# A change to a kernel

A Trainium2 kernel in raw Bass. Each change is traced through the code before it is run; then its result is given, and at the end why.

## The inputs

From the reference program:

~~~python
D_MODEL = 1024
BATCH = 1
SEQ = 256
DEPTH = 1
CHUNK = 64
D_POOL = D_MODEL // 2
POOL_WINDOWS = (2, 4, 8, 16)
POOL_GROUPS = len(POOL_WINDOWS)
POOL_GROUP_DIM = D_POOL // POOL_GROUPS
D_CONV = D_MODEL // 2
CONV_WIDTH = 3
D_IN = D_POOL + 3 * D_CONV + 2 * D_MODEL
N_KEYS = 128
N_EXPERTS = N_KEYS * N_KEYS
PEER_HEADS = 8
PEER_QUERY_DIM = 256
PEER_HALF = PEER_QUERY_DIM // 2
PEER_TOPK = 16
PEER_TOKEN_BLOCK = 128
RMS_EPS = 1e-6
DEPTH_2 = 2
N_A_LAYERS = DEPTH_2 // 2
N_B_LAYERS = DEPTH_2 - N_A_LAYERS
MEM_LEN = 256
MEM_HEADS = 4
MEM_HEAD_DIM = 64
MEM_W = MEM_HEADS * MEM_HEAD_DIM
MIX_W = D_MODEL
MAIN_W = MIX_W - MEM_W
GLA_HEADS = 4
GLA_DV = MAIN_W // GLA_HEADS
GLA_DK = GLA_DV // 2
GLA_RANK = 16
GLA_GATE_NORM = 16.0
GLA_CHUNK = 16
NSA_HEADS = 12
NSA_GROUPS = 4
NSA_HEAD_DIM = MAIN_W // NSA_HEADS
NSA_REP = NSA_HEADS // NSA_GROUPS
CMP_BLOCK = 32
CMP_STRIDE = 16
CMP_HIDDEN = 128
SEL_BLOCK = 64
SEL_TOPK = 16
WINDOW = 512
Q_BLOCK = 64
REL_BUCKETS = 32
def setup_inputs(seed=0):
    out = dict(first_inputs(seed))
    for name, value in second_inputs(seed + 1).items():
        if name != "x":
            out[name + "_2"] = value
    return out
def setup_inputs(seed=0):
    import zlib
    import numpy as np
    out = dict(_drawn_inputs(seed))
    spreads = {}
    factors = {'pool_scale': 3.101,
     'norm_mix_2': 5.157,
     'norm_mem_2': 8.0,
     'norm_ffn_2': 4.96,
     'conv_b_2': 8.0,
     'gla_b_gate_2': 8.0,
     'gla_out_norm_2': 8.0,
     'kv_norm_2': 8.0,
     'cmp_pos_2': 20.031,
     'cmp_b1_2': 200.0,
     'cmp_b2_2': 200.0,
     'final_norm_2': 22.917,
     'rel_bias_2': 3.903}
    for name, (base, spread) in spreads.items():
        noise = np.random.default_rng([zlib.crc32(name.encode()), seed]).standard_normal(out[name].shape)
        drawn = base * np.exp(spread * noise) if base else spread * noise
        out[name] = jnp.asarray(drawn.astype(out[name].dtype))
    for name, factor in factors.items():
        out[name] = (out[name] * factor).astype(out[name].dtype)
    return out
~~~

## The kernel

This version passes the check below. Parts that the changes do not touch are left out, as marked.

~~~python
import concourse.bass as bass
from concourse import mybir
from contextlib import ExitStack
S = 256
D = 1024
KT = D // 128
TT = S // 128
HEADS, TOPK, NKEYS = 8, 16, 128
UNITS = TT * HEADS
NBUF = 8
DEEP = 4
PAIRS = TOPK // 2
# ... lines 13 to 17 left out
GH, DK, DV = 4, 96, 192
# ... lines 19 to 21 left out
ACT_, DVE_ = "act", "dve"
# ... lines 23 to 29 left out
for _name, _c, _w in STREAM:
    SLOT0[_name] = _n
    _n += _c
GROUPS = [("mean_x", 1, DVE_), ("wina", 4, ACT_), ("mean_mem", 1, DVE_), ("win", 12, ACT_), ("bias", 2, ACT_), ("poolmap", 2, ACT_), ("mix", 8, DVE_),
# ... lines 34 to 41 stand in the diff
          ("mean_f0", 1, DVE_), ("ffn0", PLAIN, DVE_), ("mean_kv", 1, DVE_), ("kvc", 2, ACT_), ("nsamq", 1, ACT_), ("nsagl", 1, ACT_),
          ("cmp_hid", 1, ACT_), ("nsaq0", 1, ACT_), ("cmp_out", 1, DVE_), ("nsaq1", 1, ACT_), ("nsaq2", 1, ACT_),
          ("kvs0", 1, ACT_), ("cmp_s", 1, DVE_), ("kvs1", 1, ACT_), ("kvs2", 1, ACT_), ("cmp_pT", 1, ACT_), ("kvs3", 1, ACT_),
          ("wout1", 4, DVE_), ("mean_f1", 1, DVE_), ("ffn1", PLAIN, DVE_), ("mean_out", 1, DVE_)]
GROUP0, TAKER, TAKEN = {}, [], []
for _name, _c, _e in GROUPS:
    GROUP0[_name] = len(TAKER)
# ... lines 49 to 56 left out
        elif _name in ("wqa", "wqb", "wqc", "wqd", "wout", "wout0", "wout1", "memkv", "kvc", "nsamq", "nsagl"):
            USED.append(("group", GROUP0[_name] + _s + 1))
        elif _name in ("nsaq", "kvs"):
# ... lines 60 to 68 left out
        elif _name in ("glalr", "glamq"):
# ... lines 70 to 94 left out
class Steps:
    def __init__(self, eng, sem):
        self.eng, self.sem, self.n, self.at = eng, sem, 0, None
    def __call__(self, ins):
        ins.then_inc(self.sem, 1)
        self.n += 1
    def join(self):
        self.eng.wait_ge(self.sem, self.n if self.at is None else self.at + (self.n - self.n0))
# ... lines 103 to 109 left out
def program(nc, a, out):
# ... lines 111 to 114 left out
    with ctx:
        def sb(name, shape, dt=f32):
            return ctx.enter_context(nc.sbuf_tensor(name, shape, dt))
        def sem(name):
            return ctx.enter_context(nc.semaphore(name))
        wring = sb("wring", [128, RING, SLOT])
        xT = sb("xT", [128, KT, S])
        hT = sb("hT", [128, KT, S])
        cst = sb("cst", [128, CST_W])
        prm = sb("prm", [128, PRM_W])
        memk = sb("memk", [128, 2, 2, S])
        memv = sb("memv", [128, 2, TT, 256])
# ... lines 127 to 132 stand in the diff
        def phase(at=0):
            free["at"] = at
        def take(*shape, rows=128):
# ... lines 136 to 149 left out
        def C(name, w, rows=128):
            return cst[0:rows, CST[name]:CST[name] + w]
        def P(name, i=0, w=1, rows=128):
            return prm[0:rows, PRM[name] + i:PRM[name] + i + w]
        ident = C("ident", 128)
# ... lines 155 to 157 left out
        memn = [take(KT, S), take(KT, S)]
# ... lines 159 to 176 left out
        diag = take(4, 2, 128)
# ... lines 178 to 193 left out
        gate = take(DEEP, 16)
        dot = take(DEEP, 16)
        act2 = take(2, 2)
# ... lines 197 to 202 stand in the diff
        gk = take(GH, S, rows=DK)
        gg = take(2 * GH, S, rows=DK)
        gmq = take(2, S)
        glr = take(S, rows=16)
# ... lines 207 to 225 left out
        sqF = take(KT, S)
# ... lines 227 to 241 left out
        sqE = take(KT, S)
# ... lines 243 to 279 left out
        bank = [ctx.enter_context(nc.psum_tensor(f"bank{b}", [128, 512], f32)) for b in range(4)]
        wide = ctx.enter_context(nc.psum_tensor("wide", [128, 4, 512], f32))
        x_in = [sem("x_in0"), sem("x_in1")]
        prm_in = sem("prm_in")
        loaded = sem("loaded")
        more_in = sem("more_in")
        late = sem("late")
        w_full = [sem(f"w_full{r}") for r in range(RING)]
        group_full = sem("group_full")
        freed = {ACT_: sem("freed_by_act"), DVE_: sem("freed_by_dve")}
        zeroed = sem("zeroed")
        fence = {e: sem(f"fence_{e}") for e in ("pool", "dve")}
        squared = sem("squared")
        rooted = sem("rooted")
        normed = sem("normed")
        gained, folded, scaled = sem("gained"), sem("squares_folded"), sem("scaled_by_rstd")
        sact, sdve = sem("act_steps"), sem("dve_steps")
        pool_done, conv_done = sem("pool_done"), sem("conv_done")
        mixed = sem("mixed")
        added = sem("added")
        h2_ready = sem("h2_ready")
        idx_ready, fs_ready, gexp_ready = sem("idx_ready"), sem("fs_ready"), sem("gexp_ready")
# ... lines 302 to 307 stand in the diff
        a_s, a_m, a_e, a_p, a_t, a_c, a_o, a_done = [sem(n) for n in (
            "att_scores", "att_max", "att_exp", "att_probs", "att_turned", "att_probsT", "att_sum", "att_out")]
        f_lin, f_conv, f_silu, f_hid, f_down, f_sum = [sem(n) for n in (
            "ffn_lin", "ffn_conv", "ffn_silu", "ffn_hidden", "ffn_down", "ffn_summed")]
        c_moved, c_b, c_v, c_e, c_x, c_p = [sem(n) for n in (
            "cmp_windows_moved", "cmp_hidden_bias", "cmp_values", "cmp_shifted", "cmp_exp", "cmp_probs")]
        n_s, n_m, n_e, n_p, n_t, n_c, n_o, n_done = [sem(n) for n in (
            "nsa_scores", "nsa_max", "nsa_exp", "nsa_probs", "nsa_turned", "nsa_probsT", "nsa_sum", "nsa_out")]
        w_sums, h_sums, prod, kept, joined = [sem(n) for n in (
            "weight_sums", "hidden_sums", "products", "products_kept", "products_joined")]
        stored = sem("stored")
# ... lines 319 to 331 left out
        def _(sp):
            for h in range(2):
                sp.dma_start(xT[:, 4 * h:4 * h + 4, :], a["xT"][:, 4 * h:4 * h + 4, :]).then_inc(x_in[h], 16)
                if h == 0:
                    sp.dma_start(cst[:], a["cst"]).then_inc(loaded, 16)
            for name, slots, width in STREAM:
# ... lines 338 to 343 stand in the diff
                        sp.wait_ge({"group": group_full, "down": f_down, "sum": f_sum}[kind], more + count)
                    sp.dma_start(wring[:, (n0 + s) % RING, 0:width], a[name][slot]).then_inc(w_full[(n0 + s) % RING], 16)
                rounds = (slots - RING) // RING if slots >= 3 * RING else 0
                for s in range(RING if rounds else 0):
                    load(s, s)
                    if name == "win" and s == 1:
                        sp.dma_start(prm[:], a["prm"]).then_inc(prm_in, 16)
                if name == "win":
                    sp.dma_start(memT, a["memT"]).then_inc(more_in, 16)
                    sp.dma_start(invcnt, a["invcnt"]).then_inc(more_in, 16)
# ... lines 354 to 361 left out
            for n in range(4):
                sp.wait_ge(normed, 8 * 10 + 2 * n + 2)
                sp.dma_start(out[:, 2 * n:2 * n + 2, :], hT[:, 2 * n:2 * n + 2, :]).then_inc(stored, 16)
            sp.wait_ge(stored, 64)
        @block.gpsimd
        def _(pool):
            def gather(u):
                pool.wait_ge(idx_ready, u + 1)
                pool.sem_inc(fence["pool"])
                for r in range(TOPK):
                    n = u * TOPK + r
                    if n >= NBUF:
                        pool.wait_ge(v_used, n - NBUF + 1)
# ... lines 375 to 378 left out
            def fold(sq_, before):
                for n in range(1, 4):
                    pool.wait_ge(squared, before + n + 1)
                    if n > 1:
                        pool.wait_ge(folded, fold.n)
                    nc.gpsimd.tensor_tensor(sq_[:, 0:2, :], sq_[:, 0:2, :], sq_[:, 2 * n:2 * n + 2, :], ALU.add).then_inc(folded, 1)
                    fold.n += 1
            fold.n = 0
            def weight_sums(layer, n):
# ... lines 388 to 396 left out
                TT_(s1, a21, a22, ALU.add).then_inc(w_sums, 1)
# ... lines 398 to 402 left out
            def hidden_sums(layer, norms):
                b11, b12, b21, b22 = [hT[:, 4 * kh:4 * kh + 4, 128 * t:128 * t + 128] for kh in range(2) for t in range(2)]
                t1, t2, t3, t4 = [hsum[:, q] for q in range(4)]
                pool.wait_ge(normed, norms)
# ... lines 407 to 418 left out
            rows = a["rows"].tensor
            pool.dma_start(onehots, a["onehot"]).then_inc(onehot_in, 16)
            fold(sq, 0)
            fold(sqm, 4)
            pool.wait_ge(freed[ACT_], TAKEN[GROUP0["bias"] + 1])
            pool.dma_start(a["rows"], tb).then_inc(bias_dram, 16)
            pool.dma_start(a["turned"],
                           tb[:, 512:896].unsqueeze(1).broadcast_to([12, 128, 384])).then_inc(bias_dram, 16)
            pool.wait_ge(bias_dram, 32)
            fold(sq, 8)
# ... lines 429 to 434 stand in the diff
            for n in range(LEVELS - 1):
                m = 1 << n
                pool.wait_ge(g_cs, 1 if m <= 8 else 2)
                if n >= 3:
                    pool.wait_ge(g_qk, n - 2)
                c = cs[0 if m <= 8 else 1].rearrange("p h (c j) -> p (h c) j", j=2 * m)
# ... lines 441 to 447 stand in the diff
            for i in range(6):
                pool.dma_start(biasC[15 * i:15 * i + 15], bass.AP(rows, ((i % 2) * 3 + i // 2) * 896, [[16, NC], [6 * 896, 2], [1, S]]))\
# ... lines 450 to 462 stand in the diff
            steps = Steps(act, sact)
            def copy(o, i, scale=1.0, func=ACT.Copy, bias=None):
                kw = {"bias": bias} if bias is not None else {}
                return nc.scalar.activation(o, i, func, scale=scale, **kw)
            def full(stage, i=0):
                act.wait_ge(group_full, GROUP0[stage] + i + 1)
                return bank[(GROUP0[stage] + i) % 4]
            def halves(b, rows=128):
                return b[0:rows, :].rearrange("p (a t) -> p a t", a=2)
            def square(o, i, wait, at):
                for n in range(4):
                    act.wait_ge(wait, at[n])
                    copy(o[:, 2 * n:2 * n + 2, :], i[:, 2 * n:2 * n + 2, :], func=ACT.Square).then_inc(squared, 1)
            def root(stage, i=0, rows=128, n=S):
                b = full(stage, i)[0:rows, 0:n]
                copy(b, b, func=ACT.Sqrt, bias=eps[0:rows]).then_inc(rooted, 1)
            act.preload_act_table(ACT.Sqrt)
            for n in range(4):
                act.wait_ge(x_in[n // 2], 16)
                copy(sq[:, 2 * n:2 * n + 2, :], xT[:, 2 * n:2 * n + 2, :], func=ACT.Square).then_inc(squared, 1)
            act.wait_ge(zeroed, 6)
            root("mean_x")
            square(sqm, memT, more_in, [32] * 4)
            for i in range(8):
                b = full("wina", i) if i < 4 else full("win", i - 4)
                if i < 2:
                    act.wait_ge(scaled, i + 1)
                if i == 0:
# ... lines 491 to 496 stand in the diff
                for s in range(4):
                    act.wait_ge(group_full, i * 4 + (GROUP0["win"] + s + 5))
                    copy(zg[:, bass.ds(i * 8 + 2 * s, 2), :], halves(bank[(GROUP0["win"] + s) % 4]),
                         func=ACT.Sigmoid).then_inc(freed[ACT_], 1)
            for i in range(2):
                n = 512 if i == 0 else 384
                copy(tb[:, 512 * i:512 * i + n], full("bias", i)[0:12, 0:n])\
# ... lines 504 to 512 left out
            def queries(i, b):
                copy(qTa[:, 2 * i:2 * i + 2, :], halves(b)).then_inc(freed[ACT_], 1)
            def exps(u):
                k = u % DEEP
                act.wait_ge(fs_ready, u + 1)
                nc.scalar.activation(gexp[:, k, :], fs[:, k, :], ACT.Exp, bias=negm[:, k:k + 1],
                                     accum_out=gsum[:, k:k + 1]).then_inc(gexp_ready, 1)
            def keep_scores(stage, i, t, c):
                u = t * HEADS + 2 * c
                copy(scores[:, u:u + 2, :], halves(full(stage, i))).then_inc(freed[ACT_], 1)
# ... lines 523 to 528 stand in the diff
                elif u == 1 and p == 1:
                    queries(6, full("wqd", 2))
                elif (u, p) in ((1, 7), (2, 1)):
                    c = 2 if u == 1 else 3
                    for t in range(TT):
                        keep_scores("scores_d", 2 * (c - 2) + t, t, c)
                elif u in (2, 3) and p == 5:
# ... lines 536 to 541 stand in the diff
            queries(1, full("wqb"))
            keep_head("scores_b", 1)
            exps(0)
            for i in range(2):
                queries(2 + i, full("wqc", i))
            exps(1)
            for t in range(TT):
                keep_scores("scores_c", t, t, 1)
            queries(4, full("wqd", 0))
            for u in range(UNITS):
# ... lines 552 to 557 stand in the diff
                    if n >= 4:
                        act.wait_ge(v_used, 2 * n - 6)
                    for e in range(2):
                        ins = copy(diag[:, n % 4, e, :], ident, scale=wv[:, k, 2 * p + e:2 * p + e + 1])
                    ins.then_inc(diags, 1)
                    if u == HEADS and p == 0:
                        act.wait_ge(v_used, HEADS * TOPK)
                        copy(peer_o[:, 0, 0:512], wide[:, 2, :]).then_inc(peer_out, 1)
# ... lines 566 to 577 stand in the diff
                E, _, m, s_, _, _, _ = job_bufs(layer)
                act.wait_ge(a_m, J + 1)
                for j in range(2):
                    src = wide[:, J % 2, j * S:(j + 1) * S]
# ... lines 582 to 586 left out
            def turned(J):
# ... lines 588 to 590 left out
                copy(Pt[:, J % 2], wide[:, 2, :].rearrange("p (a b) -> p a b", b=128)).then_inc(a_c, 1)
            def summed(J):
# ... lines 593 to 596 left out
                copy(mo[lo:lo + 64, h // 2, :], wide[lo:lo + 64, 3, 0:S]).then_inc(a_done, 1)
            def decay(n):
                act.wait_ge(g_dif, n + 1)
                steps(copy(dec[n % 3], dec[n % 3], func=ACT.Abs))
                steps.join()
                copy(dec[n % 3], dec[n % 3], func=ACT.Exp, scale=-1.0 / 16).then_inc(g_exp, 1)
            def keep_v(i):
                c, t = divmod(i, 2)
# ... lines 605 to 612 stand in the diff
                if h % 2:
# ... lines 614 to 619 stand in the diff
            steps.join()
            steps(copy(ge, ge, func=ACT.Exp, scale=-1.0))
            steps.join()
            copy(ge, ge, func=ACT.Ln, bias=1.0).then_inc(g_l, 1)
            copy(gq[:, 2:4, :], halves(full("gla_qk1", 0), DK), scale=float(DK) ** -0.5).then_inc(freed[ACT_], 1)
            copy(gk[:, 0:2, :], halves(full("gla_qk1", 1), DK)).then_inc(freed[ACT_], 1)
            for n in range(3):
                decay(n)
            copy(gk[:, 2:4, :], halves(full("gla_qk1", 2), DK)).then_inc(freed[ACT_], 1)
            keep_v(0)
            copy(gmq, halves(full("gla_mq")), scale=0.125).then_inc(freed[ACT_], 1)
# ... lines 631 to 652 left out
            for n in range(2):
                copy(sqC[0:DK, 4 * n:4 * n + 4, :], wide[0:DK, 2 * n:2 * n + 2, :].rearrange("p a (b t) -> p (a b) t", b=2),
                     func=ACT.Square).then_inc(g_sq, 1)
# ... lines 656 to 660 left out
            def ffn(stage, layer):
# ... lines 662 to 684 left out
                def keep_product(j):
# ... lines 686 to 689 left out
                    copy(p1s, bank[(g0 + 3) % 4][:, 0:128]).then_inc(kept, 1)
# ... lines 691 to 742 left out
            def keep_kv(i):
                copy(ksw[:, i] if i < 2 else vsw[:, i - 2], halves(full(f"kvs{i}"))).then_inc(freed[ACT_], 1)
# ... lines 745 to 751 left out
            def nsa_turned(J):
# ... lines 753 to 756 left out
                copy(nP[:, J % 2, 0:blocks, :], wide[:, 2, 0:blocks * 128].rearrange("p (a b) -> p a b", b=128)).then_inc(n_c, 1)
# ... lines 758 to 801 left out
        def _(dve):
            steps = Steps(dve, sdve)
            V = nc.vector
            def full(stage, i=0):
                dve.wait_ge(group_full, GROUP0[stage] + i + 1)
                return bank[(GROUP0[stage] + i) % 4]
            def halves(b, rows=128):
                return b[0:rows, :].rearrange("p (a t) -> p a t", a=2)
            def norm(stage, src, outs):
                b = full(stage)
                norm.n += 1
                dve.wait_ge(rooted, norm.n)
                steps(V.reciprocal(b[:, 0:S], b[:, 0:S]))
                steps.join()
                for dst, gain, col in outs:
                    for k in range(KT):
                        V.scalar_tensor_tensor(out=dst[:, k, :], in0=src[:, k, :], scalar=P(gain, col + k), in1=b[:, 0:S],
                                               op0=ALU.mult, op1=ALU.mult).then_inc(normed, 1)
                dve.drain().then_inc(freed[DVE_], 1)
            norm.n = 0
            def gain(dst, src, col, k):
                V.tensor_scalar(dst[:, k, :], src[:, k, :], col[:, k:k + 1], None, ALU.mult).then_inc(gained, 1)
            def inverse(stage):
                b = full(stage)
                norm.n += 1
                dve.wait_ge(rooted, norm.n)
                V.reciprocal(rstd[:], b[:, 0:S]).then_inc(freed[DVE_], 1)
                dve.wait_ge(freed[DVE_], TAKEN[GROUP0[stage]])
            def scale(stage, i=0):
                b = full(stage, i)
                V.tensor_tensor(halves(b), halves(b), rstd[:].unsqueeze(1).broadcast_to([128, 2, S]), ALU.mult).then_inc(scaled, 1)
            def finish(dst, src, col):
                for k in range(KT):
                    V.scalar_tensor_tensor(out=dst[:, k, :], in0=src[:, k, :], scalar=col[:, k:k + 1], in1=rstd[:],
                                           op0=ALU.mult, op1=ALU.mult).then_inc(normed, 1)
# ... lines 837 to 840 left out
            V.memset(eps[:], EPS).then_inc(zeroed, 1)
            dve.wait_ge(loaded, 16)
            for k in range(KT):
                dve.wait_ge(x_in[k // 4], 16)
                gain(xg0, xT, C("g_mix", 8), k)
            inverse("mean_x")
            scale("wina", 0)
            finish(hT, xT, C("g_mix", 8))
# ... lines 849 to 854 stand in the diff
            dve.wait_ge(more_in, 32)
            src = zp[0]
            for g in range(4):
                dst = zp[1 + g % 2]
                sh = 1 << g
                steps(V.tensor_tensor(dst[:, g:4, 16:16 + S], src[:, g:4, 16:16 + S], src[:, g:4, 16 - sh:16 - sh + S], ALU.add))
# ... lines 861 to 876 left out
            V.tensor_tensor(convT, cy, zc[:, 4:8, :], ALU.mult).then_inc(conv_done, 1)
            dve.wait_ge(freed[ACT_], TAKEN[GROUP0["poolmap"] + 1])
            dve.wait_ge(conv_done, 1)
            for m in range(KT):
# ... lines 881 to 883 left out
                V.tensor_tensor(mixtmp[:, m % 2], halves(b), zg.rearrange("p (g k) t -> p g k t", g=2)[:, :, m, :],
                                ALU.mult).then_inc(freed[DVE_], 1)
                dve.wait_ge(freed[DVE_], TAKEN[GROUP0["mix"] + m])
                V.tensor_tensor(mT[:, m, :], mixtmp[:, m % 2, 0, :], mixtmp[:, m % 2, 1, :], ALU.add).then_inc(mixed, 1)
            def add_groups(stage, dst, col):
                for i in range(4):
                    b = full(stage, i)
                    V.tensor_tensor(xT[:, 2 * i:2 * i + 2, :], halves(b), xT[:, 2 * i:2 * i + 2, :], ALU.add)\
                        .then_inc(added, 1)
                    add_groups.n += 1
                    dve.drain().then_inc(freed[DVE_], 1)
                    dve.wait_ge(added, add_groups.n)
# ... lines 896 to 900 left out
            V.tensor_tensor(qTa[:, 0:2, :], halves(full("wqa")), rstd[:].unsqueeze(1).broadcast_to([128, 2, S]), ALU.mult)\
                .then_inc(freed[DVE_], 1)
            finish(hT, xT, P("g_ffn", 0, 8))
            def join():
                steps.join()
                dve.sem_inc(fence["dve"])
            def select(u, step):
# ... lines 908 to 943 left out
                elif step == 7:
                    join()
                    steps(V.max_index(pos[:, 8:16], fs[:, k, 8:16], flat_w))
                    V.tensor_scalar(negm[:, k:k + 1], fs[:, k, 0:1], -1.0, None, ALU.mult).then_inc(fs_ready, 1)
# ... lines 948 to 964 left out
                elif step == 12:
                    join()
                    V.scalar_tensor_tensor(out=idx[:, u, :], in0=eij[:, 0, :], scalar=float(NKEYS), in1=eij[:, 1, :],
                                           op0=ALU.mult, op1=ALU.add).then_inc(idx_ready, 1)
            def weigh(u):
                k = u % DEEP
                for r in range(TOPK):
# ... lines 972 to 974 left out
                    V.tensor_tensor_reduce(out=G[:, n % NBUF, 0:D], in0=G[:, n % NBUF, 0:D],
                                           in1=wide[:, 0:2, :].rearrange("p a b -> p (a b)"),
                                           scale=1.0, scalar=0.0, op0=ALU.mult, op1=ALU.add,
                                           accum_out=dot[:, k, r:r + 1]).then_inc(dots, 1)
                    if r == 0:
                        dve.wait_ge(gexp_ready, u + 1)
                        steps(V.reciprocal(ginv[:, k:k + 1], gsum[:, k:k + 1]))
                        join()
                        steps(V.tensor_scalar(gate[:, k, :], gexp[:, k, :], ginv[:, k:k + 1], None, ALU.mult))
                    elif u + 2 < UNITS:
# ... lines 985 to 1008 stand in the diff
            dve.wait_ge(h2_ready, 1)
            for u in range(UNITS):
                if u == HEADS:
                    dve.wait_ge(h2_ready, 2)
# ... lines 1013 to 1022 stand in the diff
            steps.join()
            for n in range(2):
                V.tensor_tensor_scan(cs[n].rearrange("p h t -> p (h t)"), reset[:, n, :], xg.rearrange("p h t -> p (h t)"),
                                     0.0, ALU.mult, ALU.add).then_inc(g_cs, 1)
            def decayed(n):
                if n >= 2:
                    dve.wait_ge(group_full, GROUP0[f"gla_p{n - 1}"] + 2)
                elif n == 0:
                    dve.wait_ge(freed[ACT_], TAKEN[GROUP0["gla_qk1"] + 2])
                dve.wait_ge(g_exp, n + 1)
                V.tensor_tensor(qe[n % 2], gq, dec[n % 3], ALU.mult)
                V.tensor_tensor(ke[n % 2], gk, dec[n % 3], ALU.mult).then_inc(g_qk, 1)
            def keep_pairs(level):
                for t in range(TT if level < LEVELS - 1 else 1):
# ... lines 1037 to 1041 left out
                    else:
                        dve.wait_ge(freed[DVE_], TAKEN[GROUP0[f"gla_p{level - 1}"] + t])
                        ins = V.copy_predicated(pairs[:, t], lvmask[:, level - 1, :].bitcast(u32).unsqueeze(1).broadcast_to(
                            [128, GH, 128]), bv)
                    ins.then_inc(freed[DVE_], 1)
# ... lines 1047 to 1090 left out
            for h in range(GH):
                b = full("gla_ms", h // 2)
                if h % 2 == 0:
                    norm.n += 1
                    dve.wait_ge(rooted, norm.n)
# ... lines 1096 to 1099 left out
                if h % 2:
                    dve.drain().then_inc(freed[DVE_], 1)
# ... lines 1102 to 1148 left out
                    def join(o, product_, own, i, after=0):
                        dve.wait_ge(prod, n * 7 + (7 * m0 + product_))
                        if after:
                            dve.wait_ge(joined, n * 7 + (7 * m0 + after))
                        V.tensor_tensor(o, own, i, ALU.add).then_inc(joined, 1)
# ... lines 1154 to 1290 left out
        def _(pe):
            MM = nc.tensor.matmul
            def begin(stage, i=0):
                g = GROUP0[stage] + i
                if g >= 4:
                    pe.wait_ge(freed[TAKER[g - 4]], TAKEN[g - 4])
                return bank[g % 4]
            def slot(name, i):
                n = SLOT0[name] + i
                pe.wait_ge(w_full[n % RING], 16 * (n // RING + 1))
                return wring[:, n % RING, :]
            def mean(stage, src, before):
                b = begin(stage)
                for k in range(KT):
                    if k % 2 == 0:
                        pe.wait_ge(squared, before + k // 2 + 1)
                    ins = MM(b[:, 0:S], C("mean_d", 128), src[:, k, :], start=k == 0, stop=k == KT - 1)
                ins.then_inc(group_full, 1)
# ... lines 1309 to 1323 left out
            def project(w, src, b, rows=128, tiles=2, kt=KT, width=None, norms=None):
                width = width or rows
                for m in range(tiles):
                    for k in range(kt):
                        if norms is not None and m == 0:
                            pe.wait_ge(normed, norms + k + 1)
                        ins = MM(b[0:rows, m * S:(m + 1) * S], w[:, (m * kt + k) * width:(m * kt + k) * width + rows],
                                 src[:, k, :], start=k == 0, stop=k == kt - 1)
                return ins
            def done(ins, stage=None):
                ins.then_inc(group_full, 1)
# ... lines 1335 to 1343 left out
            with pe.Fori(0, 3) as i:
                for s in range(4):
                    g = GROUP0["win"] + s
                    pe.wait_ge(freed[ACT_], i * 4 + (TAKEN[GROUP0["wina"] + 1] + s))
                    if s == 3:
                        pe.wait_ge(freed[DVE_], TAKEN[GROUP0["mean_mem"]])
# ... lines 1350 to 1352 left out
            pe.wait_ge(prm_in, 16)
# ... lines 1354 to 1402 left out
            def between(u, p):
# ... lines 1404 to 1415 left out
                elif u in (2, 3) and p % 2:
                    l = u - 2
                    i, m = divmod(p // 2, 2)
                    if u == 2 and p == 1:
                        pe.wait_ge(normed, 32)
                    b = begin("memkv", 2 * l + i) if m == 0 else bank[(GROUP0["memkv"] + 2 * l + i) % 4]
                    w = slot("memkv", 2 * l + i)
                    ins = values_half(w, memn[l], b, m) if i else half(w, memn[l], b, m)
# ... lines 1424 to 1437 stand in the diff
                    for j in range(2):
                        hp = 2 * h + j
                        ins = MM(b[:, (2 * t + j) * 128:(2 * t + j + 1) * 128], qTa[:, hp, t * 128:(t + 1) * 128],
                                 w[:, hp * 128:(hp + 1) * 128], start=True, stop=True)
                done(ins)
            w = slot("wqa", 0)
            done(raw(w, xg0, begin("wqa"), 8, ("mean_ffn", sq, 9)))
            w = slot("keysa", 0)
            pe.wait_ge(freed[DVE_], TAKEN[GROUP0["wqa"]])
# ... lines 1447 to 1460 left out
            done(project(slot("wqd", 0), hT, b))
            for u in range(UNITS):
                for p in range(PAIRS):
                    n = u * PAIRS + p
                    if u == HEADS - 1 and p == PAIRS - 1:
                        pe.wait_ge(dots, HEADS * TOPK)
# ... lines 1467 to 1487 stand in the diff
                b = begin(f"gla_v{i}")
                for k in range(KT):
                    ins = MM(b[:, 0:384], hT[:, k, t * 128:(t + 1) * 128], w[:, k * 384:(k + 1) * 384],
                             start=k == 0, stop=k == KT - 1)
                done(ins)
# ... lines 1493 to 1506 left out
            def give():
                pe.wait_ge(a_done, JOBS0.stop)
                pe.wait_ge(freed[ACT_], TAKEN[GROUP0["gla_v3"]])
                pe.wait_ge(freed[DVE_], TAKEN[GROUP0["gla_p8"]])
# ... lines 1511 to 1551 left out
            def values(J):
# ... lines 1553 to 1555 left out
                if J:
                    pe.wait_ge(a_done, J)
                for j in range(2):
                    for k in range(TT):
# ... lines 1560 to 1568 stand in the diff
                    b = begin("gla_gate", h // 2)
# ... lines 1570 to 1575 stand in the diff
            pair(0)
            gla_v(0)
            done(project(slot("glamq", 0), hT, begin("gla_mq")))
            pair(1)
            pe.wait_ge(freed[ACT_], TAKEN[GROUP0["gla_mq"]])
# ... lines 1581 to 1620 left out
            def ffn(stage, layer, norms, gains, mean):
# ... lines 1622 to 1628 left out
                def up_seven(j, k):
# ... lines 1630 to 1651 left out
                    if not later:
                        pe.wait_ge(h_sums, 4 * layer + 4)
                        pe.wait_ge(freed[DVE_], TAKEN[g0 + 2])
# ... lines 1655 to 1678 left out
                pe.wait_ge(normed, norms)
# ... lines 1680 to 1809 left out
            pe.wait_ge(freed[DVE_], TAKEN[GROUP0["cmp_out"]])
# ... lines 1811 to 1842 left out
                if J in BETWEEN:
                    wout1(*BETWEEN[J])
            nsa_values(len(NSA) - 1)
# ... lines 1846 to 1852 stand in the diff
    return t.transpose(0, 2, 1, 3).reshape(nt // 2, 128, 2 * kt * width)
def moving(w):
    return w.reshape(w.shape[0] // 128, 128, -1).transpose(1, 0, 2).reshape(1, 128, -1)
# ... lines 1856 to 1880 left out
    rows = np.zeros((10, 128, D), f)
# ... lines 1882 to 1955 left out
def kernel(**inputs):
# ... lines 1957 to 1963 left out
    a["rows"] = nc.dram_tensor("rows_dram", (12, 896), f32, kind="Internal").ap()
# ... lines 1965 to 1970 left out
~~~

## The check

Each version is built for the chip and then run in the instruction-level simulator with its race detector on. The run must end, and the outputs must be finite and agree with the reference within bounds. A version can fail by a data race, a semaphore race, a deadlock, NaN or inf, wrong values, a read of memory that it has not written, or a refusal by the build. The simulator fills memory that was never written with NaN and refuses most reads of bytes that still belong to an earlier tile.

## Change 1, to the kernel above

~~~diff
--- before.py
+++ after.py
@@ -34,8 +34,8 @@
           ("wout", 4, DVE_), ("mean_ffn", 1, DVE_), ("wqa", 1, DVE_), ("scores_a", 1, ACT_),
           ("wqb", 1, ACT_), ("scores_b", 1, ACT_), ("wqc", 2, ACT_), ("scores_c", 2, ACT_), ("wqd", 4, ACT_), ("scores_d", 4, ACT_),
           ("memkv", 4, ACT_),
-          ("peer_back", 4, DVE_), ("mean_fin", 1, DVE_), ("mean_mix0", 1, DVE_), ("gla_lr", 1, ACT_), ("gla_qk0", 1, ACT_),
-          ("gla_gate", 2, ACT_), ("gla_qk1", 3, ACT_), ("gla_p0", 2, DVE_), ("gla_v0", 1, ACT_), ("gla_mq", 1, ACT_), ("gla_p1", 2, DVE_),
+          ("peer_back", 2, DVE_), ("gla_lr", 1, ACT_), ("mean_mix0", 1, DVE_), ("gla_qk0", 1, ACT_),
+          ("gla_gate", 2, ACT_), ("mean_fin", 1, DVE_), ("gla_qk1", 3, ACT_), ("gla_p0", 2, DVE_), ("gla_v0", 1, ACT_), ("gla_mq", 1, ACT_), ("gla_p1", 2, DVE_),
           ("gla_p2", 2, DVE_), ("gla_v1", 1, ACT_), ("gla_p3", 2, DVE_), ("gla_p4", 2, DVE_), ("gla_v2", 1, ACT_), ("gla_p5", 2, DVE_),
           ("gla_p6", 2, DVE_), ("gla_v3", 1, ACT_), ("gla_p7", 2, DVE_), ("gla_p8", 1, DVE_), ("gla_g0", 1, ACT_), ("gla_g1", 1, ACT_),
           ("gla_ms", 2, DVE_), ("gla_g2", 1, ACT_), ("gla_g3", 1, ACT_), ("wout0", 4, DVE_),
@@ -127,6 +127,7 @@
         zero = sb("zero", [128, 512], bf16)
         eps = sb("eps", [128, 1])
         rstd = sb("rstd", [128, S])
+        fin = sb("fin", [128, 3, KT])
         AW = 31900
         arena = sb("arena", [128, AW])
         free = {"at": 0}
@@ -197,6 +198,8 @@
         wv = take(DEEP, 16)
         qTa = arena[:, 0:16 * S].rearrange("p (a b) -> p a b", b=S)
         peer_o = arena[:, 0:TT * D].rearrange("p (a b) -> p a b", b=D)
+        xgm = arena[:, 2048:4096].rearrange("p (k t) -> p k t", t=S)
+        sq_both, sq_fin = memn
         phase()
         sqC = take(KT, S)
         gq = take(GH, S, rows=DK)
@@ -302,6 +305,8 @@
         g_full = [sem(f"g_full{b}") for b in range(NBUF)]
         dots, gelu, wts, diags, v_used = sem("dots"), sem("gelu"), sem("wts"), sem("diags"), sem("v_used")
         peer_out = sem("peer_out")
+        v_low, low_out, turned_back = sem("v_low_half"), sem("low_half_out"), sem("turned_back")
+        gained0, scaled0, sq_done, fin_done = sem("gained_mix0"), sem("scaled_mix0"), sem("squares_both"), sem("squares_fin")
         onehot_in, bias_dram = sem("onehot_in"), sem("bias_dram")
         g_l, g_cs, g_dif, g_exp, g_qk, g_done, g_sq, g_out = [sem(n) for n in (
             "gate_logs", "gate_sums", "gla_to_middle", "gla_decay", "gla_decayed", "gla_summed", "gla_squared", "gla_out")]
@@ -338,6 +343,8 @@
                 n0 = SLOT0[name]
                 def load(slot, s, more=0):
                     if name == "glalr":
+                        sp.wait_ge(dots, TOPK * UNITS - 28)
+                    elif name == "glaqk" and slot == 1:
                         sp.wait_ge(dots, TOPK * UNITS - 2)
                     if n0 + s >= RING:
                         kind, count = USED[n0 + s - RING]
@@ -429,6 +436,16 @@
             pool.wait_ge(normed, 32)
             for u in range(UNITS):
                 gather(u)
+            def squares_fin(t, adds):
+                T_ = slice(128 * t, 128 * t + 128)
+                pool.wait_ge(added, adds)
+                nc.gpsimd.tensor_tensor(sq_fin[:, :, T_], xT[:, :, T_], xT[:, :, T_], ALU.mult).then_inc(fin_done, 1)
+                for n in range(1, 4):
+                    pool.wait_ge(fin_done, 4 * t + n)
+                    nc.gpsimd.tensor_tensor(sq_fin[:, 0:2, T_], sq_fin[:, 0:2, T_], sq_fin[:, 2 * n:2 * n + 2, T_], ALU.add)\
+                        .then_inc(fin_done, 1)
+            squares_fin(0, 6)
+            squares_fin(1, 8)
             pool.wait_ge(normed, 40)
             pool.dma_start(reset, a["reset"]).then_inc(late, 16)
             pool.dma_start(lvmask, a["lvmask"]).then_inc(late, 16)
@@ -441,7 +458,7 @@
                 nc.gpsimd.tensor_tensor(dec[n % 3].rearrange("p h (c j) -> p (h c) j", j=2 * m), c,
                                         c[:, :, m - 1:m].broadcast_to([DK, GH * S // (2 * m), 2 * m]), ALU.subtract)\
                     .then_inc(g_dif, 1)
-            fold(sqF, 20)
+            fold(sqF, 12)
             pool.wait_ge(added, 12)
             pool.dma_start(w1, a["w1"]).then_inc(late, 16)
             pool.dma_start(biasT, bass.AP(a["turned"].tensor, 127, [[383, 128], [128 * 384, 12], [1, S]])).then_inc(late, 16)
@@ -450,13 +467,13 @@
                     .then_inc(late, 16)
             pool.dma_start(kvx.rearrange("p a k t -> p (a k) t")[:, :, S - 16:S + 16], a["pos"]).then_inc(late, 16)
             sums(0, 56)
-            fold(sqE, 24)
+            fold(sqE, 16)
             pool.wait_ge(freed[ACT_], TAKEN[GROUP0["kvc"] + 1])
             for base in range(2):
                 for half in range(2):
                     pool.dma_start(kvx[64 * half:64 * half + 64, base, :, 0:S - 16],
                                    kvc[64 * base:64 * base + 64, :, 16 * half:16 * half + S - 16]).then_inc(c_moved, 16)
-            fold(sqF, 28)
+            fold(sqF, 20)
             sums(1, 80)
         @block.scalar
         def _(act):
@@ -491,6 +508,10 @@
                     act.wait_ge(zeroed, 4)
                 if i == 4:
                     root("mean_mem")
+                    act.wait_ge(prm_in, 16)
+                    steps(copy(fin[:, 0, :], P("g_final", 0, 8), func=ACT.Square))
+                    steps.join()
+                    steps(copy(fin[:, 1, :], fin[:, 0, :], func=ACT.Sqrt, bias=eps[:]))
                 dst = zp[0][:, 2 * i:2 * i + 2, 16:16 + S] if i < 2 else zc[:, 2 * i - 4:2 * i - 2, :]
                 copy(dst, halves(b)).then_inc(freed[ACT_], 1)
             with act.Fori(0, 2) as i:
@@ -523,6 +544,9 @@
             def memory(i):
                 dst = memv[:, i // 2] if i % 2 else memk[:, i // 2]
                 copy(dst, halves(full("memkv", i))).then_inc(freed[ACT_], 1)
+            def both(t, k):
+                return copy(sq_both[:, k, 128 * t:128 * t + 128], xT[:, k, 128 * t:128 * t + 128], func=ACT.Square,
+                            scale=fin[:, 1, k:k + 1])
             def evict(u, p):
                 if u < 2 and p == 5:
                     queries(5 + 2 * u, full("wqd", 1 + 2 * u))
@@ -536,6 +560,13 @@
                     memory(2 * (u - 2))
                 elif u in (3, 4) and p == 2:
                     memory(2 * (u - 3) + 1)
+                elif u == HEADS + 1 and p < 4:
+                    if p == 0:
+                        act.wait_ge(added, 6)
+                        steps.join()
+                    for k in (2 * p, 2 * p + 1):
+                        ins = both(0, k)
+                    ins.then_inc(sq_done, 1)
             def keep_head(stage, h):
                 copy(scores.rearrange("p (t h) n -> p t h n", t=TT)[:, :, h, :], halves(full(stage))).then_inc(freed[ACT_], 1)
             keep_head("scores_a", 0)
@@ -552,6 +583,14 @@
                 k = u % DEEP
                 for p in range(PAIRS):
                     n = u * PAIRS + p
+                    if n == UNITS * PAIRS - 1:
+                        for e in range(2):
+                            act.wait_ge(dots, 2 * n + 1 + e)
+                            copy(act2[:, p % 2, e:e + 1], dot[:, k, 2 * p + e:2 * p + e + 1], func=ACT.Gelu).then_inc(gelu, 1)
+                            act.wait_ge(wts, n + 1 + e)
+                            act.wait_ge(v_used, 2 * n - 6)
+                            copy(diag[:, n % 4, e, :], ident, scale=wv[:, k, 2 * p + e:2 * p + e + 1]).then_inc(diags, 1)
+                        continue
                     act.wait_ge(dots, 2 * n + 2)
                     copy(act2[:, p % 2, :], dot[:, k, 2 * p:2 * p + 2], func=ACT.Gelu).then_inc(gelu, 1)
                     act.wait_ge(wts, n + 1)
@@ -566,12 +605,12 @@
                     evict(u, p)
                 if u + 2 < UNITS:
                     exps(u + 2)
-            act.wait_ge(v_used, UNITS * TOPK)
-            copy(peer_o[:, 1, 0:512], wide[:, 2, :]).then_inc(peer_out, 1)
+            act.wait_ge(v_low, 1)
+            copy(peer_o[:, 1, 0:512], wide[:, 2, :]).then_inc(low_out, 1)
             act.preload_act_table(ACT.Sqrt)
-            square(memn[0], xT, added, [7, 7, 8, 8])
-            root("mean_fin")
-            square(sqC, xT, normed, [34, 36, 38, 40])
+            for k in range(KT):
+                act.wait_ge(added, 7 + k // 4)
+                both(1, k).then_inc(sq_done, 1)
             root("mean_mix0")
             def expo(J):
                 layer, kind, h, tt = JOBS[J]
@@ -605,8 +644,13 @@
                 copy(gv[:, t, 384 * c:384 * c + 384], full(f"gla_v{i}")[:, 0:384]).then_inc(freed[ACT_], 1)
             def keep_g(i):
                 copy(gg[:, 2 * i:2 * i + 2, :], halves(full(f"gla_g{i}"), DK), func=ACT.Silu).then_inc(freed[ACT_], 1)
-            copy(glr, full("gla_lr")[0:16, 0:S]).then_inc(freed[ACT_], 1)
-            copy(gq[:, 0:2, :], halves(full("gla_qk0"), DK), scale=float(DK) ** -0.5).then_inc(freed[ACT_], 1)
+            b = full("gla_lr")
+            act.wait_ge(scaled0, 1)
+            act.wait_ge(fin_done, 8)
+            copy(glr, b[0:16, 0:S]).then_inc(freed[ACT_], 1)
+            b = full("gla_qk0")
+            act.wait_ge(scaled0, 2)
+            copy(gq[:, 0:2, :], halves(b, DK), scale=float(DK) ** -0.5).then_inc(freed[ACT_], 1)
             for h in range(GH):
                 b = full("gla_gate", h // 2)
                 ins = copy(xg[:, h, :], b[0:DK, (h % 2) * S:(h % 2 + 1) * S], func=ACT.Identity, bias=P("b_gate", h, rows=DK))
@@ -614,6 +658,7 @@
                     ins.then_inc(freed[ACT_], 1)
                 else:
                     steps(ins)
+            root("mean_fin")
             steps.join()
             act.wait_ge(freed[ACT_], TAKEN[GROUP0["gla_gate"] + 1])
             steps(copy(ge, xg, func=ACT.Abs))
@@ -849,6 +894,7 @@
             scale("wina", 1)
             dve.wait_ge(prm_in, 16)
             dve.wait_ge(more_in, 32)
+            V.tensor_tensor(fin[:, 2, :], P("g_final", 0, 8), P("norm_mix", 0, 8), ALU.mult)
             norm("mean_mem", memT, [(memn[0], "norm_mem", 0), (memn[1], "norm_mem", 8)])
             dve.wait_ge(freed[ACT_], TAKEN[GROUP0["wina"] + 1])
             dve.wait_ge(zeroed, 5)
@@ -985,24 +1031,35 @@
                         select(u + 2, r - 1)
                     if r == 1:
                         steps.join()
-                    if r % 2:
+                    if u * PAIRS + p == UNITS * PAIRS - 1:
+                        dve.wait_ge(gelu, n)
+                        V.tensor_tensor(wv[:, k, r:r + 1], act2[:, p % 2, r % 2:r % 2 + 1], gate[:, k, r:r + 1], ALU.mult).then_inc(wts, 1)
+                    elif r % 2:
                         dve.wait_ge(gelu, u * PAIRS + p + 1)
                         V.tensor_tensor(wv[:, k, 2 * p:2 * p + 2], act2[:, p % 2, :], gate[:, k, 2 * p:2 * p + 2],
                                         ALU.mult).then_inc(wts, 1)
                     if u == HEADS and r == 1:
                         keep_sum(0)
                     if u == HEADS and r in (5, 7):
-                        add_back(r // 2 - 2)
+                        add_back(r // 2 - 2, full("peer_back", r // 2 - 2))
+                    if u == HEADS and r in (9, 11):
+                        gain0(r // 2 - 4)
             def keep_sum(t):
                 dve.wait_ge(v_used, HEADS * TOPK * (t + 1))
                 V.tensor_copy(peer_o[:, t, 512:1024], wide[:, 3, :]).then_inc(peer_out, 1)
-            def add_back(n):
+            def add_back(n, b):
                 t, k = divmod(n, 2)
-                b = full("peer_back", n)
                 o = xT[:, 4 * k:4 * k + 4, t * 128:t * 128 + 128]
                 V.tensor_tensor(o, b[:].rearrange("p (k q) -> p k q", k=4), o, ALU.add).then_inc(added, 1)
                 add_groups.n += 1
-                dve.drain().then_inc(freed[DVE_], 1)
+                if n < 2:
+                    dve.drain().then_inc(freed[DVE_], 1)
+            def gain0(n):
+                t, k4 = divmod(n, 2)
+                dve.wait_ge(added, 5 + n)
+                for k in range(4 * k4, 4 * k4 + 4):
+                    V.tensor_scalar(xgm[:, k, 128 * t:128 * t + 128], xT[:, k, 128 * t:128 * t + 128], fin[:, 2, k:k + 1], None,
+                                    ALU.mult).then_inc(gained0, 1)
             for u in range(2):
                 for step in range(13):
                     select(u, step)
@@ -1013,10 +1070,16 @@
                 weigh(u)
             keep_sum(1)
             for n in range(2, 4):
-                add_back(n)
+                dve.wait_ge(turned_back, n - 1)
+                add_back(n, wide[:, n - 2, :])
+                gain0(n)
+            inverse("mean_mix0")
+            b = full("gla_lr")
+            V.tensor_tensor(b[0:16, 0:S], b[0:16, 0:S], rstd[0:16, :], ALU.mult).then_inc(scaled0, 1)
+            finish(hT, xT, fin[:, 2, :])
+            b = full("gla_qk0")
+            V.tensor_tensor(halves(b, DK), halves(b, DK), rstd[0:DK, :].unsqueeze(1).broadcast_to([DK, 2, S]), ALU.mult).then_inc(scaled0, 1)
             norm("mean_fin", xT, [(xT, "g_final", 0)])
-            dve.wait_ge(normed, 40)
-            norm("mean_mix0", xT, [(hT, "norm_mix", 0)])
             dve.wait_ge(g_l, 1)
             dve.wait_ge(late, 32)
             steps(V.scalar_tensor_tensor(out=xg, in0=xg, scalar=0.0, in1=ge, op0=ALU.min, op1=ALU.subtract))
@@ -1424,14 +1487,35 @@
                     if m:
                         done(ins)
                 elif u == HEADS and p in (1, 2):
-                    back(p - 1)
-            def back(n):
+                    done(back(p - 1, begin("peer_back", p - 1)))
+                elif u == HEADS + 2 and p == 1:
+                    mean_both(0, begin("mean_mix0"), 4)
+                elif u == UNITS - 1 and p == 2:
+                    pe.wait_ge(gained0, 8)
+                    lead("gla_lr", begin("gla_lr"), slot("glalr", 0), 16, 0, 0)
+                elif u == UNITS - 1 and p in (4, 6):
+                    b = begin("gla_qk0") if p == 4 else bank[GROUP0["gla_qk0"] % 4]
+                    lead("gla_qk0", b, slot("glaqk", 0), DK, p // 2 - 2, 0)
+            def back(n, b):
                 t, k4 = divmod(n, 2)
-                b = begin("peer_back", n)
                 for k in range(4):
                     ins = nc.tensor.transpose(b[:, k * 128:(k + 1) * 128],
                                               peer_o[:, t, (4 * k4 + k) * 128:(4 * k4 + k + 1) * 128], ident)
-                done(ins)
+                return ins
+            def mean_both(t, b, squares):
+                for k in range(KT):
+                    pe.wait_ge(sq_done, squares + t * (k + 1))
+                    ins = MM(b[:, 128 * t:128 * t + 128], C("mean_d", 128), sq_both[:, k, 128 * t:128 * t + 128],
+                             start=k == 0, stop=k == KT - 1)
+                return ins
+            def lead(stage, b, w, rows, m, t):
+                for k in range(KT):
+                    if t and stage == "gla_lr":
+                        pe.wait_ge(gained0, 8 + k + 1)
+                    ins = MM(b[0:rows, m * S + 128 * t:m * S + 128 * t + 128],
+                             w[:, (m * KT + k) * rows:(m * KT + k + 1) * rows], xgm[:, k, 128 * t:128 * t + 128],
+                             start=k == 0, stop=k == KT - 1)
+                return ins
             def score_head(stage, h, w):
                 b = begin(stage)
                 for t in range(TT):
@@ -1467,21 +1551,30 @@
                         token_rows(1)
                     if u == HEADS and p == 0:
                         pe.wait_ge(peer_out, 2)
-                    pe.wait_ge(diags, n + 1)
+                    end = n == UNITS * PAIRS - 1
                     for e in range(2):
+                        if e == 0 or end:
+                            pe.wait_ge(diags, n + 1 + e)
                         r = 2 * n + e
                         for h in range(2):
+                            if end and e and h:
+                                ins.then_inc(v_low, 1)
                             ins = MM(wide[:, 2 + h, :], diag[:, n % 4, e, :], G[:, r % NBUF, D + 512 * h:D + 512 * (h + 1)],
                                      start=r % (HEADS * TOPK) == 0, stop=r % (HEADS * TOPK) == HEADS * TOPK - 1)
                         ins.then_inc(v_used, 1)
                     between(u, p)
-            pe.wait_ge(peer_out, 4)
-            for n in range(2, 4):
-                back(n)
-            mean("mean_fin", memn[0], 12)
-            mean("mean_mix0", sqC, 16)
+            pe.wait_ge(dots, UNITS * TOPK)
+            pe.wait_ge(low_out, 1)
+            back(2, wide[:, 0, :]).then_inc(turned_back, 1)
+            pe.wait_ge(peer_out, 3)
+            back(3, wide[:, 1, :]).then_inc(turned_back, 1)
+            done(lead("gla_lr", bank[GROUP0["gla_lr"] % 4], slot("glalr", 0), 16, 0, 1))
+            done(mean_both(1, bank[GROUP0["mean_mix0"] % 4], 4))
+            for m in range(2):
+                ins = lead("gla_qk0", bank[GROUP0["gla_qk0"] % 4], slot("glaqk", 0), DK, m, 1)
+            done(ins)
             def gla_qk(stage, i, slot_):
-                done(project(slot("glaqk", slot_), hT, begin(stage, i), rows=DK))
+                done(project(slot("glaqk", slot_), hT, begin(stage, i), rows=DK, norms=None if i else 32))
             def gla_v(i):
                 c, t = divmod(i, 2)
                 w = slot("glav", c)
@@ -1560,9 +1653,6 @@
                         ins = MM(wide[:, 3, j * 128:(j + 1) * 128], memv[:, layer, k, h // 2 * 128:(h // 2 + 1) * 128],
                                  Pt[:, J % 2, 2 * j + k, :], start=k == 0, stop=k == TT - 1)
                 ins.then_inc(a_o, 1)
-            b = begin("gla_lr")
-            done(project(slot("glalr", 0), hT, b, rows=16, tiles=1, norms=40))
-            gla_qk("gla_qk0", 0, 0)
             pe.wait_ge(freed[ACT_], TAKEN[GROUP0["gla_lr"]])
             for h in range(GH):
                 if h % 2 == 0:
@@ -1570,6 +1660,11 @@
                 ins = MM(b[0:DK, (h % 2) * S:(h % 2 + 1) * S], P("w_gate_up", DK * h, DK, rows=16), glr, start=True, stop=True)
                 if h % 2:
                     done(ins)
+            b = begin("mean_fin")
+            pe.wait_ge(fin_done, 8)
+            for k in range(2):
+                ins = MM(b[:, 0:S], C("mean_d", 128), sq_fin[:, k, :], start=k == 0, stop=k == 1)
+            done(ins)
             for i in range(3):
                 gla_qk("gla_qk1", i, i + 1)
             pe.wait_ge(freed[ACT_], TAKEN[GROUP0["gla_qk1"] + 2])
@@ -1846,7 +1941,7 @@
             for half in range(2):
                 wout1(KT - 1, half)
             ffn("ffn1", 1, 80, 32, ("mean_f1", sqF, 18))
-            mean("mean_out", sqF, 32)
+            mean("mean_out", sqF, 24)
 def pack(w, width=128):
     kt, nt = w.shape[0] // 128, w.shape[1] // width
     t = w.reshape(kt, 128, nt, width).transpose(2, 1, 0, 3).reshape(nt // 2, 2, 128, kt * width)
~~~

### Trace

1. The hunks, in order.
- GROUPS: "peer_back" 4 to 2; "gla_lr" and "mean_mix0" come ahead of "gla_qk0"; "mean_fin" goes behind "gla_gate". Bank numbers shift.
- SBUF: new `fin` [128,3,8]; `xgm` = arena 2048:4096; `sq_both, sq_fin = memn`.
- New semaphores: `v_low`, `low_out`, `turned_back`, `gained0`, `scaled0`, `sq_done`, `fin_done`.
- SP: glalr waits for dots 228, glaqk slot 1 for dots 254.
- Pool: `squares_fin`; the `fold` bases drop by 8.
- ACT: `fin` rows 0 and 1, `both` in `evict`, the last pair split per element, low half evicted early, a moved `root("mean_fin")`, new waits before `glr` and `gq`.
- DVE: `fin` row 2, the last pair split, `add_back(n, b)`, `gain0`, `inverse`/`finish` for mix0.
- PE: `mean_both`, `lead`, split diag waits, back into `wide`, moved `mean_fin`, `mean_out` base 24.

2. Groups and banks. Counting GROUPS: mean_x 0, wina 1-4, mean_mem 5, win 6-17, bias 18-19, poolmap 20-21, mix 22-29, wout 30-33, mean_ffn 34, and so on to memkv 51-54. Then peer_back 55-56 (banks 3, 0), gla_lr 57 (1), mean_mix0 58 (2), gla_qk0 59 (3), gate 60-61 (0, 1), mean_fin 62 (2), gla_qk1 63-65. PE issues `done` for back 0, back 1, gla_lr, mean_both, qk0, gates, mean_fin: the same order. `begin("mean_mix0")` needs memkv 3 freed, done by ACT at u=4. `begin("gla_qk0")` needs group 55, freed by the drain in `add_back(0)`. DVE frees mean_mix0 by `inverse`, then mean_fin by `norm`; roots run in that order too. The group bookkeeping is consistent.

3. Do the half-bank accumulations damage each other? mean_both t=0 writes columns 0:128 from start to stop, and t=1 later writes 128:256. The Trainium skill's page on PSUM says the first matmul of a group clears bits over the bank and quadrants, not data, so a finished t=0 half survives. lead for qk0 likewise finishes every 128-column piece before the next starts.

4. Counts of `squared`. Two sets of four are gone: 12 after mean_ffn, then 16, 20, 24, 28. The fold bases 12, 16, 20 and the `mean_out` base 24 agree. The `folded` counts (9, then 18 for mean_f1) are untouched because `squares_fin` uses `fin_done`. `normed` reaches 40 by `finish(hT...)` and 48 by mean_fin; `norms=32` then waits for 33 to 40, which are the hT writes.

5. `fin`. ACT waits `prm_in` 16 at i=4. The prm load sits behind win slot 1 on SP; DVE already waits for it ahead of mean_mem, and no wait in the printed load needs ACT's copy of win 0. Row 1 is sqrt(g²+eps), read in `both` after `steps.join()`. DVE's row 2 precedes `norm("mean_mem")`, which joins and drains. The algebra gives x·g·n over sqrt(mean(x²(g²+eps))+eps), where eps stands for eps²; negligible if x²g² is not tiny.

6. xT and memn. `both(0, k)` waits added 6, which is wout's 4 plus add_back 0 and 1. `squares_fin(1, 8)` reads after all adds. fin_done counts 1+3 per half, so the waits 4t+n give 1, 2, 3 and 5, 6, 7, and the end is 8. DVE's overwrite of xT in mean_fin comes after PE's fin_done 8 and ACT's root. `add_back(1)` waits group_full for peer_back 1, past memkv, so memn is no longer read. Does `glr` overwrite `sq_fin`? The arena start of memn is left out; the printed `fin_done` 8 wait covers Pool's use, and rows 0 and 1 cannot be placed from the printed lines.

7. `gained0`. gain0 at r=9 and 11 of u=8 gives 4 and 8; PE waits 8 at u=15, p=2. The second halves give 9 to 16, matching `8 + k + 1`. sq_done is 4 from `evict` and then 5 to 12, matching `squares + t * (k + 1)`. SP's dots 228 falls at u=14, r=3, before PE needs glalr at u=15.

8. The last pair, ACT side. For pair n=127, p=7: `act.wait_ge(dots, 2 * n + 1 + e)` is 255, then 256. `gelu` is incremented once a pair for pairs 0 to 126, so it stands at 127. The e=0 copy makes it 128 and the e=1 copy 129. ACT then waits `wts` n+1+e, that is 128 and 129. A first pair for comparison: one gelu increment, and DVE waits `u * PAIRS + p + 1` = 1. A middle pair, u=8, p=0: both say 65.

9. The last pair, DVE side: `dve.wait_ge(gelu, n)`. Which n is this? The lines that bind n in `weigh` (972-974) are left out, but n indexes `G[:, n % NBUF, 0:D]`, one row per r. Pool's gather has `n = u * TOPK + r`, and PE reads `G[:, r % NBUF, ...]` with r = 2n+e, which is 254 and 255 in the last pair, slots 6 and 7. No line between that use and the wait rebinds n. So n at u=15, r=14 is 15·16+14 = 254. Could another n fit? The wait that matches ACT is 128, and 128 % 8 = 0 is not slot 6, so n cannot be 128 while indexing G properly.

10. Consequence. gelu is at 128 after ACT's e=0 and the wait is for 254. ACT's next instruction waits `wts` 128, which only the DVE instruction behind the gelu wait would raise. Even with both copies gelu ends at 129. No other printed line increments gelu. DVE stops at r=14 of u=15; dots stops at 255, so ACT cannot get past wts 128, and PE waits diags 128, which never comes.

11. Remaining places. `v_low` is attached to the matmul on wide[:, 2] of the last row, and `low_out` reads that bank while PE writes wide[:, 3]: another bank. `back(2, wide[:, 0])` follows dots 256, so DVE no longer reads wide 0:2. `turned_back` 1 and 2 match n-1. `scaled0` 1 and 2 match. None of these is reached before the stop.

12. Weighing. Everything up to the last pair closes on printed counts, except the arena placement, which stays unseen. The one certain fault on every schedule is `dve.wait_ge(gelu, n)` with n = 254 against a maximum of 129. The run is forecast to hang in the last pair of the expert loop.

Verdict before the run: it deadlocks (chance of passing: 4 in 100).

### Result

The version deadlocked.

~~~text
DeadlockException: Deadlock detected!
simulate(): machine quiescent with 37 timeline(s) still parked — deadlock:
  core 0 I-1705: parked on SemWait { wait: SyncWait { sync_type: semaphore, id: 127, ant_name: Some("added"), wait_mode: sem_ge_imm, wait_value: Some(8), wait_reg: None }, receive_overhead_ns: 35 }
  core 0 I-170: parked on SemWait { wait: SyncWait { sync_type: semaphore, id: 110, ant_name: Some("group_full"), wait_mode: sem_ge_imm, wait_value: Some(58), wait_reg: None }, receive_overhead_ns: 0 }
  core 0 I-3067: parked on SemWait { wait: SyncWait { sync_type: semaphore, id: 142, ant_name: Some("wts"), wait_mode: sem_ge_imm, wait_value: Some(128), wait_reg: None }, receive_overhead_ns: 4 }
  core 0 I-5898: parked on SemWait { wait: SyncWait { sync_type: semaphore, id: 141, ant_name: Some("gelu"), wait_mode: sem_ge_imm, wait_value: Some(254), wait_reg: None }, receive_overhead_ns: 7 }
[cut]
~~~

## Trying a fix

Step 10 of the trace found this: the parked gelu wait for 254 is DVE's `dve.wait_ge(gelu, n)`, and wts 128 is ACT behind it. The repair supplies counts 128 and 129 for r = 14 and 15. The remaining parked lines are cut.

~~~diff
--- before.py
+++ after.py
@@ -1033,5 +1033,5 @@
                         steps.join()
                     if u * PAIRS + p == UNITS * PAIRS - 1:
-                        dve.wait_ge(gelu, n)
+                        dve.wait_ge(gelu, u * PAIRS + p + 1 + r % 2)
                         V.tensor_tensor(wv[:, k, r:r + 1], act2[:, p % 2, r % 2:r % 2 + 1], gate[:, k, r:r + 1], ALU.mult).then_inc(wts, 1)
                     elif r % 2:
~~~

With u = 15 and p = 7 the waits become 128 and 129, exactly what ACT's two copies raise, and each `wts` increment releases the next copy. The matching `dots`, `wts` and `diags` counts close. The risk is a second fault in the tail that the hang hid: the placement of `sq_fin` against `glr` and `xg` is not printed, and the reordered norms have not yet run. The printed counts there agree, which weighs toward a pass. Chance of passing: 82 in 100.

The patched version passed the check.

The run confirms that the hang is gone and the rest of the changed program passes, though it was not run on a chip. The patch cures the fault and gives up nothing: the last pair stays split. In the try, "The remaining parked lines are cut" is false of two: waits for `added` 8 and `group_full` 58 are printed. The forecast's open point, where `sq_fin` lies against `glr` and `xg`, rests on left-out lines; no run tested it alone.

## Why change 1 failed

The rule comes from the code's own counts: a wait for at least a count must name a value that the increments can reach without any instruction that the wait itself holds back. Before the change DVE waited at odd `r` only, for `u * PAIRS + p + 1`, a pair count that matched ACT's one increment per pair. A chip would hang too (not run): the Trainium skill's page on debugging hangs lists an unsatisfiable set of semaphore waits as a cause.

The trace in hindsight. The trace's forecast was right, and by the real cause; steps 8 to 10 decided it. Step 9 inferred the binding of `n`, which is left out, from the index into `G`; the message bears it out. Step 10 goes wrong in "dots stops at 255, so ACT cannot get past wts 128": `dots` does stop at 255, but that meets ACT's wait for the first element; what holds ACT is the missing `wts` increment. Steps 5 and 6 left the size of the eps term and the arena placement open. The patched version keeps those lines, so its pass settles them for the check's inputs only.

To carry over. When a change splits a paired step into single elements, recompute every wait value on each engine that takes part, with the loop variable's meaning in that scope: here one name counts rows on DVE and pairs on ACT.
